# A change to a kernel

A Trainium2 kernel in raw Bass. Each change is traced through the code before it is run; then its result is given, and at the end why.

## The inputs

From the reference program:

~~~python
D_MODEL = 1024
BATCH = 1
SEQ = 1024
DEPTH = 1
DEC_BATCH = 8
DEC_SEQ = 1
PAST_LEN = 2048
PAGE_SIZE = 128
NSA_H = 8
NSA_G = 2
NSA_HPG = NSA_H // NSA_G
HD = 64
ROT_DIM = HD // 4
ROPE_THETA = 500000.0
CMP_BLOCK = 32
CMP_STRIDE = 16
CMP_HID = 128
SLC_BLOCK = 64
N_SEL = 16
SLC_QBLOCK = 64
WINDOW = 512
WIN_QBLOCK = 128
ML_H = 4
ML_D = 128
ML_W = ML_H * ML_D
CONV_W = 4
MLSTM_CHUNK = 64
MEM_T = 256
MEM_H = 4
MEM_HD = 128
MEM_W = MEM_H * MEM_HD
N_BRANCH = 3
BRANCH_W = 512
FFN_HID = -(-8 * D_MODEL // (3 * 256)) * 256
EPS = 1e-6
IN_WIDTHS = (NSA_H * HD, 3 * NSA_H, 2 * NSA_G * HD, 2 * NSA_G * HD, 2 * NSA_G * HD,
             ML_W, ML_W, ML_H, ML_H, MEM_W, N_BRANCH * D_MODEL)
IN_W = sum(IN_WIDTHS)
F32 = jnp.float32
kernel_name = 'hybrid_nsa_mlstm_memory_decoder_step'
~~~

The reference program's inputs, by name, type and shape:

~~~text
x_prompt: float32 [1, 1024, 1024]
x_sample: float32 [8, 1, 1024]
cache_kv_cmp: float32 [160, 128, 2, 2, 64]
cache_kv_slc: float32 [160, 128, 2, 2, 64]
cache_kv_win: float32 [8, 512, 2, 2, 64]
cache_kv_mem: float32 [8, 256, 4, 2, 128]
state_C: float32 [8, 4, 128, 128]
state_n: float32 [8, 4, 128]
state_m: float32 [8, 4]
state_conv: float32 [8, 3, 512]
page_table: int32 [8, 16]
mem_prompt: float32 [1, 256, 1024]
norm_mix: float32 [1024]
w_in: float32 [1024, 5920]
q_norm: float32 [64]
k_norm_cmp: float32 [64]
k_norm_slc: float32 [64]
k_norm_win: float32 [64]
cmp_pe: float32 [32, 2, 64]
cmp_w1: float32 [2, 2048, 128]
cmp_b1: float32 [2, 128]
cmp_w2: float32 [2, 128, 64]
conv_w: float32 [4, 512]
conv_b: float32 [512]
w_ml_q: float32 [4, 128, 128]
w_ml_k: float32 [4, 128, 128]
w_ml_v: float32 [4, 128, 128]
b_igate: float32 [4]
b_fgate: float32 [4]
ml_norm: float32 [4, 128]
norm_mem: float32 [1024]
w_mem_kv: float32 [1024, 1024]
mem_q_norm: float32 [128]
mem_k_norm: float32 [128]
w_branch: float32 [3, 512, 1024]
w_out: float32 [1024, 1024]
norm_ffn: float32 [1024]
w_ffn_in: float32 [1024, 5632]
w_ffn_out: float32 [2816, 1024]
~~~

## The kernel

This version passes the check below. Parts that the changes do not touch are left out, as marked.

~~~python
from contextlib import ExitStack
import numpy as np
import concourse.bass as bass
from concourse import mybir
F32 = mybir.dt.float32
FR = mybir.dt.float32r
I32 = mybir.dt.int32
ALU = mybir.AluOpType
ACT = mybir.ActivationFunctionType
AX = mybir.AxisListType
P = 128
D = 1024
KT = D // P
S = 1024
QT = S // P
B = 8
T = S + B
TT = QT + 1
# ... lines 19 to 22 left out
H, G, HPG, HD = 8, 2, 4, 64
# ... lines 24 to 28 left out
MH, MD = 4, 128
L = 128
NCK = S // L
# ... lines 32 to 40 left out
def constant_table():
# ... lines 42 to 50 left out
    put("ident", p == f)
# ... lines 52 to 111 left out
def high(nc, hi, x):
    return nc.scalar.activation(hi, x, ACT.Copy)
# ... lines 114 to 122 left out
        ins = nc.tensor.matmul(out, wl, xh, start=False, stop=(last and k == n - 1))
    return ins
def build(nc, I, O):
    top = ExitStack()
    Stage.retired = []
    with top:
# ... lines 129 to 131 left out
        brT, brR = pair(nc, top, "brT", [P, 12, T])
        ps = top.enter_context(nc.psum_tensor("ps", [P, 8, 512], F32))
        M = dict(nc=nc, I=I, O=O, cst=cst, x2=x2, xnT=xnT, brT=brT, ps=ps)
# ... lines 135 to 137 left out
        M.update(x2R=x2R, xnR=xnR, brR=brR)
# ... lines 139 to 162 left out
def stage_norm(M):
    nc, I, cst, x2, xnT, ps, c = (M[k] for k in ("nc", "I", "cst", "x2", "xnT", "ps", "c"))
# ... lines 165 to 167 left out
    with Stage(nc, "norm") as st:
# ... lines 169 to 171 left out
        gm = st.sb("gain", [P, 2, KT])
# ... lines 173 to 181 left out
        with st.block() as block:
# ... lines 183 to 207 left out
            def _(act):
                def scale(g):
                    lo, hi = groups[g]
                    act.wait_ge(rooted, g + 1)
                    for t in range(lo, hi):
                        if t % 2:
                            nc.scalar.activation(X(t), X(t), ACT.Copy, scale=rs[:, t:t + 1]).then_inc(scaled_a, 1)
# ... lines 215 to 227 left out
            def _(dve):
                def store(t):
                    for kk in range(2):
# ... lines 231 to 236 left out
                        gain = gm[:, 0 if t < TT else 1, 4 * kk:4 * kk + 4]
                        nc.vector.tensor_tensor(dst, src, bc(gain, 2, w), ALU.mult).then_inc(stored, 1)
# ... lines 239 to 259 left out
            def _(pe):
                pe.wait_ge(in_c, 16)
                pe.wait_ge(in_g, 32)
                nc.tensor.transpose(ps[:, 4, 0:2 * KT], gr[:, :], c("ident")[0:2 * KT, 0:2 * KT]).then_inc(g_turned, 1)
                n = 0
                for t in range(NT):
# ... lines 266 to 269 left out
                    for kk in range(2):
                        if n >= 4:
                            pe.wait_ge(stored, n - 3)
                        for a in range(4):
                            k = 4 * kk + a
                            ins = nc.tensor.transpose(ps[:, n % 4, a * P:(a + 1) * P],
                                                      X(t)[:, k * P:(k + 1) * P], c("ident"))
# ... lines 277 to 282 left out
def stage_ml_proj(M):
    nc, I, O, xnT, brT, ps, c = (M[k] for k in ("nc", "I", "O", "xnT", "brT", "ps", "c"))
    row = M["row"]
    uT, sigo, cT = brT[:, 0:4, :], brT[:, 4:8, :], brT[:, 8:12, :]
    NOUT = 8 * NB3
    with Stage(nc, "mlp") as st:
# ... lines 289 to 309 left out
        g_cleared, g_high, g_low, gated, g_kept, g_added = (
            sem(n) for n in ("g_cleared", "g_high", "g_low", "gated", "g_kept", "g_added"))
# ... lines 312 to 314 left out
        with st.block() as block:
# ... lines 316 to 341 left out
            def _(pe):
                n = 0
                for j in range(8):
# ... lines 345 to 358 left out
                    if j == 0:
                        pe.wait_ge(in_small, 16 * 8)
                        for h in range(MH):
                            ins = nc.tensor.transpose(ps[:, 6, h * 24:(h + 1) * 24],
                                                      sc[:, h * P:(h + 1) * P], c("ident")[0:24, 0:24])
                        ins.then_inc(st_turned, 1)
                    if j == 3:
# ... lines 366 to 368 left out
                        for b in range(NB3):
# ... lines 370 to 375 left out
                            ins.then_inc(gated, 1)
                    if j == 4:
                        pe.wait_ge(g_added, NB3)
                        pe.wait_ge(kept, 4 * NB3)
                        for h in range(MH):
                            ins = nc.tensor.transpose(ps[0:11, 7, h * P:(h + 1) * P],
                                                      uT[:, h, S - 3:T], c("ident"))
                        ins.then_inc(tl_turned, 1)
            @block.scalar
            def _(act):
# ... lines 386 to 393 left out
                for j in range(8):
# ... lines 395 to 400 left out
                    for b in range(NB3):
# ... lines 402 to 411 left out
                        nc.scalar.activation(dst, ps[:, n % 6, 0:BLK],
                                             ACT.Copy if j < 4 else ACT.Sigmoid).then_inc(kept, 1)
                        n += 1
                    if j == 3:
                        for b in range(NB3):
                            act.wait_ge(gated, b + 1)
                            for q, name in enumerate(("ig", "lf")):
                                ins = nc.scalar.activation(row(name)[0:MH, tok(b)],
                                                           ps[at_low[q]:at_low[q] + MH, 6 + b % 2, 0:BLK], ACT.Copy)
# ... lines 421 to 478 left out
def stage_mlstm(M):
    nc, I, O, brT, ps, c = (M[k] for k in ("nc", "I", "O", "brT", "ps", "c"))
    row = M["row"]
    uT, sigo, cT = brT[:, 0:4, :], brT[:, 4:8, :], brT[:, 8:12, :]
    with Stage(nc, "ml") as st:
        qT = st.sb("qT", [P, MH, T])
        kT = st.sb("kT", [P, MH, T])
        ktm = brT[:, 0:4, 0:S].rearrange("p h (c e) -> p c h e", e=MD)
        va = st.sb("va", [P, NCK, MH, MD + 1])
# ... lines 488 to 490 left out
        tok = st.sb("tok", [P, NCK, 4, MH])
        m0 = st.sb("m0", [MH, B])
        gain = st.sb("gain", [P, MH])
        mS = st.sb("mS", [MH, B])
        with Stage(nc, "mlq") as s2:
# ... lines 496 to 506 left out
            with s2.block() as block:
                @block.sync
                def _(sp):
                    sp.dma_start(m0[:, :], I["state_m"].rearrange("b h -> h b"),
                                 allow_slow_non_contiguous=True).then_inc(in_m, 16)
                    sp.dma_start(gain[:, :], I["ml_norm"].rearrange("h e -> e h"),
# ... lines 513 to 523 left out
                def _(pe):
# ... lines 525 to 535 left out
                    for t in range(NCK):
# ... lines 537 to 555 left out
                    for t in range(NCK):
# ... lines 557 to 564 left out
                    for t in range(NCK):
                        ins = nc.tensor.transpose(ps[:, 6 + t // 4, t % 4 * P:(t % 4 + 1) * P],
                                                  row("stack")[:, t * L:(t + 1) * L], c("ident"))
# ... lines 568 to 575 left out
                def _(act):
# ... lines 577 to 581 left out
                    for h in range(MH):
                        for i in range(2):
                            for b in range(NB3):
                                act.wait_ge(projected, n + 1)
                                nc.scalar.activation((qT if i == 0 else kT)[:, h, b * BLK:(b + 1) * BLK],
                                                     ps[:, n % 6, 0:BLK], ACT.Copy,
                                                     scale=MD ** -0.5 if i == 0 else 1.0).then_inc(kept, 1)
                                n += 1
                    for t in range(NCK):
                        act.wait_ge(projected, n + 1)
                        nc.scalar.activation(va[:, t, :, 0:MD], ps[:, n % 6, :].rearrange("p (h e) -> p h e", h=MH),
                                             ACT.Copy).then_inc(kept, 1)
                        n += 1
                    act.wait_ge(projected, n + 1)
                    nc.scalar.activation(vs[:, :, :].rearrange("p h e -> p (h e)"), ps[0:B, n % 6, :],
                                         ACT.Copy).then_inc(kept, 1)
                    n += 1
                    act.wait_ge(projected, n + 1)
                    nc.scalar.activation(vsT[:, :, :].rearrange("p h e -> p (h e)"), ps[:, n % 6, 0:MH * B],
                                         ACT.Copy).then_inc(kept, 1)
# ... lines 602 to 607 left out
                    for t in range(NCK):
                        act.wait_ge(projected, n + 1)
                        nc.scalar.activation(ktm[:, t, :, :], ps[:, n % 6, :].rearrange("p (h e) -> p h e", h=MH),
                                             ACT.Copy).then_inc(kept, 1)
                        n += 1
                @block.vector
                def _(dve):
# ... lines 615 to 636 left out
                    chain.link(dve, nc.vector.tensor_tensor(
                        ch(stack, 32)[:, 1:, :], ch(mr, 0)[:, 0:NCK - 1, L - 1:L].to_broadcast([MH, NCK - 1, L]),
                        ch(mm, 0)[:, 1:, :], ALU.subtract))
                    chain.link(dve, nc.vector.tensor_tensor(
                        ch(stack, 64), ch(stack, 0), ch(mm, 0)[:, :, L - 1:L].to_broadcast([MH, NCK, L]),
# ... lines 642 to 644 left out
                    chain.link(dve, nc.vector.tensor_tensor(
                        sm[:, 0, 1:NCK], ch(mr, 0)[:, 0:NCK - 1, L - 1], ch(mm, 0)[:, 1:, L - 1], ALU.subtract))
# ... lines 647 to 653 left out
                    for a in range(4):
                        ins = nc.vector.tensor_tensor(dg[:, a, :, :], bc(sm[:, a, :], 1, MH),
                                                      bc(c("ident")[0:MH, 0:MH], 2, B), ALU.mult)
                        ins.then_inc(diag, 1)
                    nc.vector.memset(tmp[:, 0:1], 0.0).then_inc(rows_ready, 1)
                    for t in range(0, NCK, 4):
# ... lines 660 to 666 left out
        mlstm_chunks(M, st, qT, kT, ktm, va, bcs, tok, gain)
        mlstm_sample(M, st, qT, kT, vs, vsT, bcs, gain)
def mlstm_chunks(M, st, qT, kT, ktm, va, bcs, tok, gain):
    nc, I, O, brT, ps, c = (M[k] for k in ("nc", "I", "O", "brT", "ps", "c"))
    row = M["row"]
    sigo, Htm = brT[:, 4:8, 0:S], brT[:, 8:12, 0:S].rearrange("p h (c e) -> p h c e", e=MD)
    N, VE = NCK * 2, MD + 1
    with Stage(nc, "mlc") as s2:
# ... lines 675 to 684 left out
        ss = s2.sb("ss", [P, NCK, MH])
        junk = s2.sb("junk", [P, 2, 2, MD])
        sem = s2.sem
        (prep, scored, masked, weighed, wready, kready, read, done_pe, interk, numbered, stated, squared, meaned,
         rooted, normed, turned, gated, out) = (
            sem(n) for n in ("prep", "scored", "masked", "weighed", "wready", "kready", "read", "done_pe",
                             "interk", "numbered", "stated", "squared", "meaned", "rooted", "normed", "turned",
                             "gated", "out"))
# ... lines 693 to 695 left out
        with s2.block() as block:
            @block.tensor
            def _(pe):
# ... lines 699 to 711 left out
                def second(n):
                    t, p, i = n // 2, n % 2, n % 2
                    bank = lambda k, j: ps[:, 2 * k + i, j * VE:(j + 1) * VE]
                    if n >= 2:
                        pe.wait_ge(interk, n - 1)
# ... lines 717 to 732 left out
                first(0)
                for n in range(N):
                    if n + 1 < N:
                        first(n + 1)
                    second(n)
# ... lines 738 to 747 stand in the diff
            def _(pool):
                def root(t):
                    pool.wait_ge(meaned, t + 1)
                    m = mean[:, t % 2, :]
                    nc.gpsimd.tensor_tensor(m, m, c("mhalf").to_broadcast([P, MH]), ALU.pow).then_inc(rooted, 1)
                for n in range(N):
# ... lines 754 to 762 left out
                root(NCK - 2)
                root(NCK - 1)
            @block.scalar
            def _(act):
# ... lines 767 to 776 left out
                for n in range(N):
# ... lines 778 to 788 left out
                    for j in range(2):
                        ins = nc.scalar.activation(inter[:, i, j, :], ps[:, 2 + i, j * VE:(j + 1) * VE], ACT.Copy,
                                                   scale=tok[:, t, 1, 2 * p + j:2 * p + j + 1])
                    ins.then_inc(interk, 1)
                    if n >= 2:
                        square(n - 2)
                square(N - 2)
                square(N - 1)
            @block.vector
            def _(dve):
                chain.link(dve, nc.vector.tensor_copy(selm[:, :, :],
                                                      bc(c("ident")[0:MH, 0:MH], 2, P)))
# ... lines 801 to 816 left out
                def average(t):
                    d, m = den[:, t % 3, :], mean[:, t % 2, :]
                    dve.wait_ge(squared, 2 * t + 2)
                    chain.link(dve, nc.vector.scalar_tensor_tensor(m, ss[:, t, :], 1.0 / MD, d, ALU.mult, ALU.mult))
                    chain.link(dve, nc.vector.tensor_tensor(m, m, d, ALU.mult))
                    nc.vector.tensor_scalar(m, m, EPS, None, ALU.add).then_inc(meaned, 1)
# ... lines 823 to 830 left out
                    dve.wait_ge(weighed, n + 1)
                    if n >= 2:
                        dve.wait_ge(done_pe, n - 1)
                    nc.vector.tensor_tensor(wT[:, i, :, :], wgt[:, i, :, :], pairs(ps[:, i, 2 * L:4 * L]),
                                            ALU.mult).then_inc(wready, 1)
                def gate(n):
# ... lines 837 to 843 stand in the diff
                for n in range(N):
                    t, p, i = n // 2, n % 2, n % 2
                    if n + 1 < N:
                        mask(n + 1)
                    dve.wait_ge(done_pe, n + 1)
                    for j in range(2):
# ... lines 850 to 853 left out
                    dve.wait_ge(interk, n + 1)
# ... lines 855 to 857 left out
                                            inter[:, i, :, :], ALU.add).then_inc(numbered, 1)
                    if n + 1 < N:
                        weigh(n + 1)
                    if p == 1:
                        divisor(t)
                        if t >= 2:
# ... lines 864 to 875 stand in the diff
                w1 = M["x2"][:, :, :].rearrange("p t d -> p (t d)")[:, 0:4096].rearrange(
                    "p (c r h) -> p c r h", c=2, r=16)
                for cc in range(2):
                    sp.dma_start(w1[:, cc, :, :], I["cmp_w1"][cc].rearrange("(r q) h -> q r h", q=P)).then_inc(in_w1, 16)
                late = M["x2"][:, :, :].rearrange("p t d -> p (t d)")[:, LATE:]
# ... lines 881 to 888 left out
                sp.wait_ge(stated, N + 1)
# ... lines 890 to 901 left out
        ins = nc.tensor.matmul(ps[:, 7, cc:cc + 1], w1[:, cc, r, :], pe_[:, cc, r:r + 1], start=(r == 0), stop=(r == 15))
    return ins
def mlstm_sample(M, st, qT, kT, vs, vsT, bcs, gain):
    nc, I, O, brT, ps, c = (M[k] for k in ("nc", "I", "O", "brT", "ps", "c"))
    sigo = brT[:, 4:8, S:T]
    HB = MH * B
    with Stage(nc, "mls") as s2:
# ... lines 909 to 923 left out
        X0 = brT[:, :, :].rearrange("p k t -> p (k t)")[:, 8 * T:8 * T + NPG * 256]
# ... lines 925 to 933 left out
        with s2.block() as block:
# ... lines 935 to 974 left out
            def _(pe):
                cmp_bias(nc, ps, cw1, cpe, 0, 8)
                pe.wait_ge(selr, 1)
                for b in range(B):
                    if b == 2:
                        pe.wait_ge(n_in, 64)
                        nc.tensor.transpose(ps[:, 0, 0:HB], n0[:, :], c("ident")[0:HB, 0:HB]).then_inc(nturn, 1)
# ... lines 982 to 999 left out
                nc.tensor.transpose(ps[0:HB, 6, 0:P], nT[:, :, :].rearrange("p h b -> p (h b)"),
                                    c("ident")).then_inc(oth, 1)
                cmp_bias(nc, ps, cw1, cpe, 20, 28)
            @block.vector
            def _(dve):
                P1 = lambda x: x.rearrange("p (h b) -> p h b", h=MH)
                dve.wait_ge(cleared, 2)
                for r in (0, LO):
                    chain.link(dve, nc.vector.tensor_copy(sel[r:r + B, :, :],
                                                          bc(c("ident")[r:r + B, r:r + B], 2, P)))
# ... lines 1010 to 1060 left out
                chain.link(dve, nc.vector.tensor_tensor(hT[:, :, :], hT[:, :, :], bc(gain[:, :], 2, B), ALU.mult))
# ... lines 1062 to 1074 left out
def stage_tok_proj(M, A):
    nc, I, O, xnT, brT, x2, ps, memT, c = (M[k] for k in ("nc", "I", "O", "xnT", "brT", "x2", "ps", "memT", "c"))
# ... lines 1077 to 1100 left out
    with Stage(nc, "tok") as st:
# ... lines 1102 to 1131 left out
        in_g, meaned, sqrted, rooted, kready, mready, gated, mkept = (
            sem(n) for n in ("in_g", "meaned", "sqrted", "rooted", "kready", "mready", "gated", "mkept"))
# ... lines 1134 to 1145 left out
        with st.block() as block:
# ... lines 1147 to 1225 left out
            def _(act):
# ... lines 1227 to 1251 left out
                for n, (g, t) in enumerate(steps):
                    act.wait_ge(projected, n + 1)
                    m = B if t == QT else P
                    if g in TOK_X:
# ... lines 1256 to 1260 left out
                        nc.scalar.activation(dst, part, ACT.Copy).then_inc(kept, 1)
# ... lines 1262 to 1268 left out
                    if (g, t) == (4, 1):
                        for cc in range(2):
                            for tt in range(2):
                                nc.scalar.activation(kvm5[:, tt, :, cc, :], ps[:, mem_bank(cc, tt), :].rearrange(
                                    "p (h d) -> p h d", h=XH), ACT.Copy).then_inc(mkept, 1)
# ... lines 1274 to 1278 left out
                    if (g, t) == (5, 5):
                        act.wait_ge(kept, xlast[GATES] + 1)
                        nc.scalar.activation(gk[:, :, 0:24], gk[:, :, 0:24], ACT.Sigmoid).then_inc(gated, 1)
# ... lines 1282 to 1356 left out
def stage_turn(M, A):
    nc, I, O, ps, c = (M[k] for k in ("nc", "I", "O", "ps", "c"))
# ... lines 1359 to 1361 left out
    with Stage(nc, "turn") as st:
# ... lines 1363 to 1383 left out
        with st.block() as block:
# ... lines 1385 to 1390 left out
            def _(pe):
                for n, (kind, r, half) in enumerate(items):
# ... lines 1393 to 1396 left out
                    for a in range(4):
# ... lines 1398 to 1402 left out
                        ins = nc.tensor.transpose(ps[0:m, n % 4, a * P:(a + 1) * P], src, c("ident"))
# ... lines 1404 to 1423 left out
                for g in range(G):
                    ins = nc.tensor.transpose(ps[0:HD, 1, g * 64:g * 64 + NC], ko[:, g, :],
                                              c("ident")[0:NC, 0:NC])
                ins.then_inc(kturn, 1)
            @block.scalar
            def _(act):
                for n, (kind, r, half) in enumerate(items):
# ... lines 1431 to 1433 left out
                    elif n % 2 == 0:
                        act.wait_ge(turned, n + 1)
                        for dst, rows in rows_x(n):
                            ins = nc.scalar.activation(dst, rows, ACT.Copy)
# ... lines 1438 to 1483 left out
def stage_cmp_prompt(M, A):
    nc, ps, c = (M[k] for k in ("nc", "ps", "c"))
    q, gk, kc2, vc2, acc = (A[k] for k in ("q", "gk", "kc2", "vc2", "acc"))
    HP = H // 2
    with Stage(nc, "cmp") as st:
# ... lines 1489 to 1503 left out
        with st.block() as block:
            @block.tensor
            def _(pe):
                def turn(i):
                    if i >= 2:
                        pe.wait_ge(qkept, i - 1)
                    for pr in range(HP):
                        ins = nc.tensor.transpose(ps[:, i % 2, pr * P:(pr + 1) * P],
                                                  q[:, i, pr * P:(pr + 1) * P], c("ident"))
# ... lines 1513 to 1523 left out
                def turn_p(i):
# ... lines 1525 to 1529 left out
                    for pr in range(HP):
                        ins = nc.tensor.transpose(ps[:, 4 + i % 2, pr * P:(pr + 1) * P],
                                                  p_[:, i % 2, 2 * pr:2 * pr + 2, :].rearrange("p h n -> p (h n)"),
                                                  c("ident"))
# ... lines 1534 to 1558 left out
            def _(act):
                def keep_q(i):
# ... lines 1561 to 1563 left out
                    nc.scalar.activation(qT[:, i % 2, :, :].rearrange("p h q -> p (h q)"), ps[:, i % 2, :],
                                         ACT.Copy).then_inc(qkept, 1)
                def keep_p(i):
# ... lines 1567 to 1569 left out
                    nc.scalar.activation(pT[:, i % 2, :, :].rearrange("p h q -> p (h q)"), ps[:, 4 + i % 2, :],
                                         ACT.Copy).then_inc(pkept, 1)
# ... lines 1572 to 1575 left out
                high(nc, idr[:, :], c("ident")).then_inc(neg_set, 1)
# ... lines 1577 to 1590 left out
            def _(dve):
# ... lines 1592 to 1616 left out
                def use(i):
                    dve.wait_ge(attended, i + 1)
                    nc.vector.tensor_tensor(
                        acc[:, :, i * P:(i + 1) * P].rearrange("p a (b d) -> p a b d", b=2),
# ... lines 1621 to 1634 left out
def stage_slc_win(M, A):
    nc, ps, c, brT = (M[k] for k in ("nc", "ps", "c", "brT"))
    qr, gk, kvsw, kT, acc = (A[k] for k in ("qr", "gk", "kvsw", "kT", "acc"))
# ... lines 1638 to 1656 left out
    with Stage(nc, "att") as st:
# ... lines 1658 to 1668 left out
        zeroed, qkept, scored, maxed, exped, pturned, pkept_a, pkept_v, attended, used, oturned, okept = (
            sem(n) for n in ("zeroed", "qkept", "scored", "maxed", "exped", "pturned", "pkept_a", "pkept_v",
                             "attended", "used", "oturned", "okept"))
# ... lines 1672 to 1677 left out
        def keep(eng, m, u):
            kind, a, n = items[m]
            bank = ps[0:HD, 4 + m % 2, :]
            if kind == "q":
                heads = lambda x, rows: x[rows, a % 2, HPG * n:HPG * (n + 1), :].rearrange("p h q -> p (h q)")
                hi = heads(qA, slice(0, HD))
                if eng is nc.scalar:
                    eng.wait_ge(pturned, m + 1)
                    for rows in (slice(HD, P), slice(0, HD)):
                        ins = nc.scalar.activation(heads(qA, rows), bank, ACT.Copy, scale=-(HD ** -0.5))
# ... lines 1688 to 1701 left out
            if by_act[m]:
                nc.scalar.activation(dst, src, ACT.Copy).then_inc(pkept_a, 1)
# ... lines 1704 to 1706 left out
        with st.block() as block:
# ... lines 1708 to 1713 left out
            def _(pe):
# ... lines 1715 to 1728 left out
                def turn_q(m):
                    _, i, g = items[m]
                    for h in range(HPG):
                        ins = nc.tensor.transpose(ps[0:HD, 4 + m % 2, h * P:(h + 1) * P],
                                                  qr[:, i, (HPG * g + h) * HD:(HPG * g + h + 1) * HD], c("ident"))
                    ins.then_inc(pturned, 1)
                def products(u):
                    pe.wait_ge(exped, u + 1)
                    for m in range(first_item[u], first_item[u + 1]):
# ... lines 1738 to 1742 left out
                        for b in range(n):
                            ins = nc.tensor.transpose(ps[:, 4 + m % 2, b * P:(b + 1) * P],
                                                      p_[:, u % 2, (a + b) * P:(a + b + 1) * P], c("ident"))
                        ins.then_inc(pturned, 1)
                def attend(u):
                    i, h, br = units[u]
                    g = h // HPG
# ... lines 1750 to 1757 stand in the diff
                        ins = nc.tensor.matmul(ps[:, 6 + u % 2, 0:P], pT[:, u % 2, b * P:(b + 1) * P],
                                               kv, start=(b == 0), stop=(b == hi - lo - 1))
                    ins.then_inc(attended, 1)
                def turn_out(i):
                    pe.wait_ge(used, (i + 1) * 2 * H)
# ... lines 1763 to 1770 stand in the diff
                scores(0)
                scores(1)
                for u in range(NU):
                    if u + 2 < NU:
                        scores(u + 2)
                    products(u)
# ... lines 1777 to 1783 left out
            def _(pool):
                pchain.link(pool, nc.gpsimd.memset(minus[:, :], -1.0))
                for u in range(NU):
# ... lines 1787 to 1789 left out
                    if u >= 4:
                        pool.wait_ge(used, u - 3)
                    gate = gk[:, i, (1 + br) * H + h:(1 + br) * H + h + 1]
                    pchain.link(pool, nc.gpsimd.tensor_tensor(f[:, k:k + 1], sm[:, k:k + 1], minus[:, :], ALU.pow))
                    nc.gpsimd.tensor_tensor(f[:, k:k + 1], f[:, k:k + 1], gate, ALU.mult).then_inc(shared, 1)
            @block.scalar
# ... lines 1796 to 1803 stand in the diff
                    i, h, br = units[u]
                    act.wait_ge(maxed, u + 1)
                    if u >= 2:
                        act.wait_ge(pturned, first_item[u - 1])
                    lo, hi = keys(u)
                    n = (hi - lo) * P
                    if u >= 4:
                        act.wait_ge(used, u - 3)
                    src = ps[:, 2 * (u % 2):2 * (u % 2) + 2, :].rearrange("p b n -> p (b n)")[:, 0:n]
                    nc.scalar.activation(p_[:, u % 2, 0:n], src, ACT.Exp, scale=-1.0,
                                         bias=mx[:, u % 4:u % 4 + 1], accum_out=sm[:, u % 4:u % 4 + 1]
                                         ).then_inc(exped, 1)
                exponentials(0)
                for u in range(NU):
                    if u + 1 < NU:
                        exponentials(u + 1)
                    for m in range(first_item[u], first_item[u + 1]):
                        keep(nc.scalar, m, u)
                    if u % (2 * H) == 2 and u > 2 * H:
                        out(act, u // (2 * H) - 1)
                out(act, QT - 1)
            @block.vector
            def _(dve):
                def maximum(u):
                    i, h, br = units[u]
                    lo, hi = keys(u)
                    n = (hi - lo) * P
                    s = ps[:, 2 * (u % 2):2 * (u % 2) + 2, :].rearrange("p b n -> p (b n)")
                    dve.wait_ge(scored, u + 1)
# ... lines 1833 to 1839 left out
                def use(u):
# ... lines 1841 to 1844 left out
                    o = acc[:, h // 2, i * P + (h % 2) * HD:i * P + (h % 2 + 1) * HD]
# ... lines 1846 to 1862 left out
def stage_mem_prompt(M, A):
    nc, O, ps, c, brT = (M[k] for k in ("nc", "O", "ps", "c", "brT"))
# ... lines 1865 to 1867 left out
    with Stage(nc, "mem") as st:
        qT = st.sb("qT", [P, 2, XH, P])
        p_ = brT[:, 0:2, :].rearrange("p a t -> p (a t)")[:, 0:2 * XH * XT].rearrange("p (b h n) -> p b h n", b=2, h=XH)
# ... lines 1871 to 1877 left out
        turned, qkept, scored, maxed, exped, normed, pturned, pkept_a, pkept_v, attended, okept = (
            sem(n) for n in ("turned", "qkept", "scored", "maxed", "exped", "normed", "pturned", "pkept_a",
                             "pkept_v", "attended", "okept"))
# ... lines 1881 to 1884 left out
        with st.block() as block:
# ... lines 1886 to 1917 left out
            def _(pe):
                for t in range(NK):
                    for h in range(XH):
                        ins = nc.tensor.transpose(ps[:, t, h * P:(h + 1) * P], kvm[:, t, h * 256:h * 256 + XD],
                                                  c("ident"))
                    ins.then_inc(kturned, 1)
                def turn(i):
                    if i:
                        pe.wait_ge(qkept, i)
                    for h in range(XH):
                        ins = nc.tensor.transpose(ps[:, 7, h * P:(h + 1) * P], mq[:, i, h * XD:(h + 1) * XD],
                                                  c("ident"))
# ... lines 1930 to 1937 left out
                def turn_p(i):
# ... lines 1939 to 1942 left out
                    for h in range(XH):
                        for k in range(NK):
                            a = (h % 2) * NK + k
                            ins = nc.tensor.transpose(ps[:, 4 + h // 2, a * P:(a + 1) * P],
                                                      p_[:, i % 2, h, k * P:(k + 1) * P], c("ident"))
                        if h % 2 == 1:
                            ins.then_inc(pturned, 1)
                def attend(i):
                    pe.wait_ge(pkept_a, i + 1)
                    pe.wait_ge(pkept_v, i + 1)
                    if i:
                        pe.wait_ge(okept, i)
# ... lines 1955 to 1975 left out
            def _(act):
                def keep_q(i):
# ... lines 1978 to 1980 left out
                    nc.scalar.activation(qT[:, i % 2, :, :].rearrange("p h q -> p (h q)"), ps[:, 7, :],
                                         ACT.Copy).then_inc(qkept, 1)
                for t in range(NK):
                    act.wait_ge(kturned, t + 1)
                    nc.scalar.activation(kmT[:, :, t * P:(t + 1) * P],
                                         ps[:, t, :].rearrange("p (h q) -> p h q", h=XH), ACT.Copy).then_inc(kkept, 1)
# ... lines 1987 to 1994 left out
                def keep_p(i):
# ... lines 1996 to 1998 left out
                    nc.scalar.activation(pT[:, i % 2, 0:2, :, :].rearrange("p h k q -> p (h k q)"),
                                         ps[:, 4, :], ACT.Copy).then_inc(pkept_a, 1)
# ... lines 2001 to 2014 left out
            def _(dve):
# ... lines 2016 to 2029 left out
                def out(i):
                    dve.wait_ge(attended, i + 1)
                    nc.vector.tensor_copy(brT[:, 8:12, i * P:(i + 1) * P],
                                          ps[:, 6, :].rearrange("p (a q) -> p a q", a=4)).then_inc(okept, 1)
# ... lines 2034 to 2052 left out
def stage_attention(M):
    nc, x2, brT, memT = (M[k] for k in ("nc", "x2", "brT", "memT"))
# ... lines 2055 to 2058 left out
    with Stage(nc, "a") as st:
# ... lines 2060 to 2067 left out
        A["kmT"] = brT[:, 2, 0:1024].rearrange("p (h t) -> p h t", h=XH)
        A["acc"] = brT[:, 0:4, 0:S]
# ... lines 2070 to 2087 left out
def stage_s_prep(M, A):
    nc, I, ps, c = (M[k] for k in ("nc", "I", "ps", "c"))
    with Stage(nc, "sp") as st:
# ... lines 2091 to 2093 left out
        with st.block() as block:
# ... lines 2095 to 2098 left out
            def _(pe):
                idb = c("ident")[0:B, 0:B]
# ... lines 2101 to 2150 left out
def stage_s_compress(M):
    nc, I, ps, c = (M[k] for k in ("nc", "I", "ps", "c"))
# ... lines 2153 to 2155 left out
    brT = M["brT"][:, :, :].rearrange("p k t -> p (k t)")
# ... lines 2157 to 2160 left out
    VE = EARLY * HD
    with Stage(nc, "sc") as st:
        X_ = st.sb("X", [P, 2, NPG * 256])
        X = lambda b: X_[:, (b - 1) % 2, :] if b else brT[:, 8 * T:8 * T + NPG * 256]
# ... lines 2165 to 2169 left out
        kcT = brT[0:HD, 0:B * G * NCS].rearrange("p (n q) -> p n q", q=NCS)
        sq = brT[:, 2048:2048 + B * G * HD].rearrange("p (n d) -> p n d", d=HD)
# ... lines 2172 to 2181 left out
        (loaded, padded, in_w, biased, w_low, turned, x_high, x_low, hid, activated, outp, okept,
         kmean, kroot, knorm, kturn, kdone, out_v, stored) = (
            sem(n) for n in ("loaded", "padded", "in_w", "biased", "w_low", "turned", "x_high",
                             "x_low", "hid", "activated", "outp", "okept", "kmean", "kroot", "knorm", "kturn",
# ... lines 2186 to 2200 left out
        with st.block() as block:
            @block.sync
            def _(sp):
# ... lines 2204 to 2216 left out
                sp.wait_ge(okept, B)
# ... lines 2218 to 2226 left out
            def _(pe):
                def fill(f):
# ... lines 2229 to 2234 left out
                    for g in range(G):
                        for j in range(4):
                            at = (4 * k + j) * 256 + g * 128
                            ins = nc.tensor.transpose(ps[:, 2 * (f % 2) + g, j * P:(j + 1) * P],
                                                      X(b)[:, at:at + 128], c("ident"))
# ... lines 2240 to 2255 left out
                def project(b):
# ... lines 2257 to 2259 left out
                    if b >= 2:
                        pe.wait_ge(okept, b - 1)
# ... lines 2262 to 2266 left out
                def turn_k(lo, hi):
                    for n in range(lo, hi):
                        ins = nc.tensor.transpose(ps[0:HD, n // 4, (n % 4) * P:(n % 4 + 1) * P], ko[:, n, :],
                                                  c("ident"))
# ... lines 2271 to 2335 left out
            def _(dve):
# ... lines 2337 to 2341 left out
                def out(b):
                    if b == 0:
                        dve.wait_ge(M["n_out"], 64)
                    dve.wait_ge(outp, b + 1)
                    o4 = ps[:, 6 + b % 2, 0:4 * HD].rearrange("p (c g d) -> p c g d", c=2, g=2)
                    nc.vector.tensor_copy(vc[:, b, :, :], o4[:, 1])
                    nc.vector.tensor_copy(ko[:, 2 * b:2 * b + 2, :], o4[:, 0]).then_inc(okept, 1)
# ... lines 2349 to 2351 left out
                def norm(n, lo, hi):
                    dve.wait_ge(okept, hi // 2)
# ... lines 2354 to 2399 left out
def stage_s_select(M, A):
    nc, ps, c = (M[k] for k in ("nc", "ps", "c"))
    kcT, vc, qcS, gT, oacc, selneg = (A[k] for k in ("kcT", "vc", "qcS", "gT", "oacc", "selneg"))
    NB, R = PAST // 64 + 1, B * H
    with Stage(nc, "ss") as st:
# ... lines 2405 to 2421 left out
        with st.block() as block:
# ... lines 2423 to 2442 left out
            def _(pe):
# ... lines 2444 to 2451 left out
                nc.tensor.transpose(ps[0:R, 1, 0:NCS], sT[:, :], c("ident")[0:NCS, 0:NCS]).then_inc(sturned, 1)
                pe.wait_ge(normed, 1)
                nc.tensor.transpose(ps[0:NCS, 2, 0:R], p_[:, :], c("ident")[0:R, 0:R]).then_inc(pturned, 1)
# ... lines 2455 to 2504 left out
def stage_s_attend(M, A):
    nc, I, ps, c, brT = (M[k] for k in ("nc", "I", "ps", "c", "brT"))
# ... lines 2507 to 2518 left out
    with Stage(nc, "sa") as st:
# ... lines 2520 to 2547 left out
        bank = lambda f: ps[:, (0, 1, 2, 7)[f % 4], :]
# ... lines 2549 to 2552 left out
        def keep(eng, f):
# ... lines 2554 to 2560 left out
            if f % 2 == 0:
                nc.scalar.activation(dst, bank(f), ACT.Copy).then_inc(kept_a, 1)
# ... lines 2563 to 2569 left out
        with st.block() as block:
# ... lines 2571 to 2584 left out
            def _(pe):
                def turn(u):
                    k, b = units[u]
                    wait_rows(pe, u)
                    for j in range(fills_of[k]):
# ... lines 2590 to 2594 left out
                        for a in range(4):
                            src = (pages[:, b % 2, 0, (4 * j + a) * P:(4 * j + a + 1) * P] if k == "slc"
                                   else rows_of(u)[:, j * 1024 + a * 256:j * 1024 + a * 256 + P])
                            ins = nc.tensor.transpose(bank(f)[:, a * P:(a + 1) * P], src, c("ident"))
# ... lines 2599 to 2616 left out
                def turn_p(u):
# ... lines 2618 to 2623 left out
                    for t in range(full):
                        ins = nc.tensor.transpose(ps[:, 5, t * nh:(t + 1) * nh], s_[0:nh, u % 2, t * P:(t + 1) * P],
                                                  c("ident")[0:nh, 0:nh])
                    if k != "mem":
                        ins = nc.tensor.transpose(ps[0:1, 5, full * nh:(full + 1) * nh],
                                                  s_[0:nh, u % 2, full * P:full * P + 1], c("ident")[0:nh, 0:nh])
# ... lines 2630 to 2674 left out
                for b in range(B):
                    nc.tensor.transpose(ps[:, 0, b * H:(b + 1) * H], oacc[:, b, :], c("ident")[0:H, 0:H])
                    ins = nc.tensor.transpose(ps[:, 1, b * XH:(b + 1) * XH], om[:, b, :], c("ident")[0:XH, 0:XH])
                ins.then_inc(oturned, 1)
            @block.scalar
            def _(act):
# ... lines 2681 to 2690 left out
                def keep_p(u):
# ... lines 2692 to 2696 left out
                    if k == "mem":
                        nc.scalar.activation(pT[:, u % 2, 0:full * nh], ps[:, 5, 0:full * nh], ACT.Copy).then_inc(pkept, 1)
                    else:
                        nc.scalar.activation(pT[:, u % 2, 0:full * nh], ps[:, 5, 0:full * nh], ACT.Copy)
                        nc.scalar.activation(pT[32 * (b // 2):32 * (b // 2) + 1, u % 2, full * nh:(full + 1) * nh],
                                             ps[0:1, 5, full * nh:(full + 1) * nh], ACT.Copy).then_inc(pkept, 1)
# ... lines 2703 to 2822 left out
    I, w = M["I"], merge_first(M)
# ... lines 2824 to 2835 left out
def stage_merge(M):
    nc, I, xnT, brT, ps, x2 = (M[k] for k in ("nc", "I", "xnT", "brT", "ps", "x2"))
# ... lines 2838 to 2846 left out
    with Stage(nc, "mg") as st:
# ... lines 2848 to 2863 left out
        projected, gated, merged, w_high, w_low, x_high, x_low, b_high, b_low = (
            sem(n) for n in ("projected", "gated", "merged", "w_high", "w_low", "x_high", "x_low", "b_high",
# ... lines 2866 to 2868 left out
        with st.block() as block:
# ... lines 2870 to 2913 left out
            def _(act):
# ... lines 2915 to 2922 left out
                def split_b(n, b):
                    high(nc, bh[:, :, tok(b)], brT[:, 4 * n:4 * n + 4, tok(b)]).then_inc(b_high, 1)
# ... lines 2925 to 2935 left out
                for s, (l, b) in enumerate(steps):
# ... lines 2937 to 2940 left out
                    nc.scalar.activation(sg[:, s % 2, :], ps[:, s % 4, 0:BLK], ACT.Sigmoid).then_inc(gated, 1)
# ... lines 2942 to 2950 left out
            def _(dve):
# ... lines 2952 to 2961 left out
                def split_b(n, b):
                    dve.wait_ge(b_high, NB3 * n + b + 1)
                    low(nc, brR[:, 4 * n:4 * n + 4, tok(b)], brT[:, 4 * n:4 * n + 4, tok(b)], bh[:, :, tok(b)]).then_inc(b_low, 1)
# ... lines 2965 to 2975 left out
                for s, (l, b) in enumerate(steps):
                    n, j = loads[l]
                    dve.wait_ge(gated, s + 1)
# ... lines 2979 to 2993 left out
class OutTail:
# ... lines 2995 to 2997 left out
        self.gain, self.ss = st.sb("gain", [P, KT]), st.sb("ss", [P, TT])
# ... lines 2999 to 3037 left out
                ins = self.nc.tensor.transpose(self.M["ps"][:, 4 + n % 4, a * P:a * P + m],
                                               self.xs[0:m, u % 2, k * P:(k + 1) * P],
                                               self.M["c"]("ident")[0:m, 0:m])
            ins.then_inc(self.turned, 1)
    def store(self, dve, u):
        t, m = self.rows(u)
        for kk in range(2):
# ... lines 3045 to 3047 left out
            self.nc.vector.tensor_tensor(self.M["xnT"][:, 4 * kk:4 * kk + 4, t * P:t * P + m], part,
                                         bc(self.gain[:, 4 * kk:4 * kk + 4], 2, m), ALU.mult).then_inc(self.stored, 1)
def stage_out(M, N):
    nc, I, xnT, ps, x2, c = (M[k] for k in ("nc", "I", "xnT", "ps", "x2", "c"))
    mixT = M["mixT"]
    with Stage(nc, "out") as st:
# ... lines 3054 to 3076 left out
        with st.block() as block:
            @block.sync
            def _(sp):
# ... lines 3080 to 3086 left out
                sp.dma_start(N.gain[:, :], I["norm_ffn"].rearrange("(k p) -> p k", p=P),
                             allow_slow_non_contiguous=True).then_inc(N.in_g, 16)
# ... lines 3089 to 3130 left out
            def _(act):
# ... lines 3132 to 3138 left out
                nc.scalar.activation(ms[:, :, 0:B], mixh[:, :, S:T].bitcast(F32), ACT.Copy).then_inc(ms_high, 1)
# ... lines 3140 to 3143 left out
                for u in range(TT - 1):
                    N.square(act, u, junk[:, :])
                    if u == 5:
                        act.wait_ge(projected, TT)
                        act.wait_ge(N.stored, 2 * 4)
                        high(nc, xh[:, :, 0:BLK], xnT[:, :, 0:BLK]).then_inc(M["f_x"], 1)
            @block.vector
            def _(dve):
# ... lines 3152 to 3179 left out
                dve.wait_ge(N.in_g, 16)
# ... lines 3181 to 3190 left out
def stage_ffn(M, N):
    nc, I, O, xnT, brT, ps, x2 = (M[k] for k in ("nc", "I", "O", "xnT", "brT", "ps", "x2"))
# ... lines 3193 to 3195 left out
    with Stage(nc, "ff") as st:
# ... lines 3197 to 3223 left out
        with st.block() as block:
# ... lines 3225 to 3300 left out
            def _(act):
# ... lines 3302 to 3307 left out
                for b in range(1, NB3):
                    act.wait_ge(N.stored, 2 * (7 if b == 1 else TT))
# ... lines 3310 to 3385 left out
def stage_tail(M):
    nc = M["nc"]
    with Stage(nc, "tl") as tl:
        N = OutTail(M, tl)
# ... lines 3390 to 3410 left out
def kernel(**inputs):
# ... lines 3412 to 3414 left out
    arrays, I, O = {}, {}, {}
# ... lines 3416 to 3420 left out
        I[name] = nc.dram_tensor(f"in_{name}", a.shape, mybir.dt.from_np(a.dtype), kind="ExternalInput").ap()
    for name, shape in OUT_SHAPES:
        O[name] = nc.dram_tensor(f"out_{name}", shape, F32, kind="ExternalOutput").ap()
# ... lines 3424 to 3426 left out
~~~

## The check

Each version is built for the chip and then run in the instruction-level simulator with its race detector on. The run must end, and the outputs must be finite and agree with the reference within bounds. A version can fail by a data race, a semaphore race, a deadlock, NaN or inf, wrong values, a read of memory that it has not written, or a refusal by the build. The simulator fills memory that was never written with NaN and refuses most reads of bytes that still belong to an earlier tile. The race detector takes semaphore waits and drains, with what follows from them, as order. Queue order serves between TensorE's matmuls and transposes, except in the row-tile case below; on another engine it does not order a compute instruction's write after an earlier compute instruction's read, whatever the distance. It also counts as data races, when nothing orders them, two engines on one PSUM bank and 32-partition quadrant, reads included; two matmuls from different row tiles of one tiling mode into one bank and quadrant; and two Pool instructions in which different Q7 cores both read or both write the same 16 partitions, the cores being counted from each operand's start partition. A wait on an engine's compute instruction covers its earlier compute instructions. Most reads of SBUF or PSUM bytes last written under another tensor's name are refused, padding included.

## Change 1, to the kernel above

~~~diff
--- before.py
+++ after.py
@@ -738,10 +738,12 @@
                 for n, (half, h) in enumerate(tail):
                     if h == 0:
                         pe.wait_ge(normed, 4 * (half + 1))
-                    if n >= 2:
-                        pe.wait_ge(gated, n - 1)
+                    if n == 2:
+                        pe.wait_ge(interk, N)
+                    if n >= 4:
+                        pe.wait_ge(gated, n - 3)
                     for a in range(4):
-                        ins = nc.tensor.transpose(ps[:, n % 2, a * P:(a + 1) * P],
+                        ins = nc.tensor.transpose(ps[:, n % 4, a * P:(a + 1) * P],
                                                   Htm[:, h, 4 * half + a, :], c("ident"))
                     ins.then_inc(turned, 1)
             @block.gpsimd
@@ -837,7 +839,7 @@
                     half, h = tail[n]
                     dve.wait_ge(turned, n + 1)
                     dst = sigo[:, h, half * 512:(half + 1) * 512]
-                    nc.vector.scalar_tensor_tensor(dst, ps[:, n % 2, :], gain[:, h:h + 1], dst,
+                    nc.vector.scalar_tensor_tensor(dst, ps[:, n % 4, :], gain[:, h:h + 1], dst,
                                                    ALU.mult, ALU.mult).then_inc(gated, 1)
                 mask(0)
                 weigh(0)
@@ -864,12 +866,11 @@
                             norm(t - 2)
                         if t >= 1:
                             average(t - 1)
+                average(NCK - 1)
+                gate(0)
                 norm(NCK - 2)
-                average(NCK - 1)
-                for n in range(4):
-                    gate(n)
                 norm(NCK - 1)
-                for n in range(4, 8):
+                for n in range(1, 8):
                     gate(n)
             @block.sync
             def _(sp):
@@ -1750,8 +1751,6 @@
                     wait_kept(pe, first_item[u + 1])
                     if u >= 2:
                         pe.wait_ge(used, u - 1)
-                    if u % 2 and u > 2 * H:
-                        pe.wait_ge(okept, (u - 1) // (2 * H))
                     lo, hi = keys(u)
                     for b in range(hi - lo):
                         kv = kvsw[:, lo + b, br * 256 + g * 128:br * 256 + (g + 1) * 128]
@@ -1763,8 +1762,8 @@
                     if i:
                         pe.wait_ge(okept, i)
                     for a in range(4):
-                        ins = nc.tensor.transpose(ps[:, 7, a * P:(a + 1) * P], acc[:, a, i * P:(i + 1) * P],
-                                                  c("ident"))
+                        ins = nc.tensor.transpose(ps[:, 6 + a // 2, (1 + a % 2) * P:(2 + a % 2) * P],
+                                                  acc[:, a, i * P:(i + 1) * P], c("ident"))
                     ins.then_inc(oturned, 1)
                 turn_q(0)
                 turn_q(1)
@@ -1796,8 +1795,9 @@
             def _(act):
                 def out(act, i):
                     act.wait_ge(oturned, i + 1)
-                    nc.scalar.activation(brT[:, 0:4, i * P:(i + 1) * P],
-                                         ps[:, 7, :].rearrange("p (a q) -> p a q", a=4), ACT.Copy).then_inc(okept, 1)
+                    nc.scalar.activation(brT[:, 0:4, i * P:(i + 1) * P].rearrange("p (k a) q -> p k a q", k=2),
+                                         ps[:, 6:8, P:3 * P].rearrange("p k (a q) -> p k a q", a=2),
+                                         ACT.Copy).then_inc(okept, 1)
                 for m in range(2):
                     keep(nc.scalar, m, 0)
                 def exponentials(u):
~~~

### Trace

1. The diff, hunk by hunk.
 - `mlstm_chunks`, PE tail: the transposes rotate over banks 0-3 instead of 0-1. There is a new `interk >= N` wait at n == 2, and the `gated` wait moves from n >= 2 to n >= 4.
 - DVE `gate`: reads bank `n % 4`.
 - DVE ending: the order becomes average(7), gate(0), norm(6), norm(7), gates 1-7.
 - `stage_slc_win`, PE `attend`: the `okept` wait for odd u is removed.
 - `turn_out`: the four transposes go to banks 6 and 7, columns 128:384, instead of all of bank 7.
 - ACT `out`: reads banks 6 and 7, columns 128:384, in one activation.

2. Tail banks. N = 16 and NCK = 8.
 - The printed reader of banks 2 and 3 is ACT: `ps[:, 2 + i, j * VE:(j + 1) * VE]`, followed by `ins.then_inc(interk, 1)`, 16 increments in all. Does transpose 2 or 3 overtake one of those reads? `pe.wait_ge(interk, N)` at n == 2 needs all 16, and n == 3 follows on the same queue.
 - Reuse: n = 4 writes bank 0 after `gated >= 1`, which is gate(0). n = 5 needs 2, n = 6 needs 3 and n = 7 needs 4. Each is the gate that read the same bank, `(n - 4) % 4 == n % 4`, so the rotation is closed.
 - The first use of banks 0 and 1 (n = 0, 1) is placed as before.

3. Could the new DVE order deadlock?
 - In the loop at t = 7 the calls are norm(5), then average(6), so six norms are issued. Transpose 0 needs `normed >= 4`, so `turned` reaches 1 and gate(0) can run before norm(6).
 - Transpose n = 4 needs `normed >= 8`, hence norm(7), and `gated >= 1`. Both come from DVE work that waits only on `turned >= 1` and on Pool's roots.
 - Pool's root(7) needs `meaned >= 8`, which average(7) now supplies earlier. average(7) needs `squared >= 16`, and ACT reaches square(15) after the loop. No cycle appears in the printed lines.

4. Does average(7) overwrite a live `mean` slot?
 - It writes slot 7 % 2 = 1. norm(5), issued earlier on DVE, was the last user of slot 1, and norm(6) still needs slot 0.
 - Queue order does not order a DVE write after an earlier read, so a wait is needed. `chain.link(dve, nc.vector.scalar_tensor_tensor(m, ss[:, t, :], ...))` in average(6) comes between the two. Its body is unseen, but average's second instruction reads the m that the first wrote, so the link must wait on completion. That wait covers norm(5) too.
 - `den` is indexed by t % 3, so t = 6 and t = 7 are apart. The reorder holds on the printed lines.

5. Shapes of the attention hunk.
 - `turn_out`: a = 0, 1 go to bank 6, columns 128:256 and 256:384. a = 2, 3 go to bank 7, same columns.
 - `out` reads `[P, 2, 2, 128]` and writes brT blocks (k a) = 0..3, which matches. Columns 0:128 stay with `attend`, so no bytes overlap.
 - A `start=True` matmul in the same bank clears written-bits, not data, as the Trainium skill's PSUM page states, so the transposed values would survive. The operands are legal.

6. Disjoint columns are not enough: the same page says that two engines on one bank and quadrant collide even on different columns, a TensorE write against a ScalarE read included. The check counts that as a data race. So what now orders `attend` against `out`?
 - There are 2H = 16 units per i. Formerly `if u % 2 and u > 2 * H: pe.wait_ge(okept, (u - 1) // (2 * H))` made attend(17) wait for `okept >= 1`, which is out(0). Since out(0) waits `oturned >= 1`, turn_out(0) must precede attend(17) on PE, or the passing version would have hung. The exact call sites in the PE loop are left out.
 - out(0) is issued by ACT at u = 18 (`u % (2 * H) == 2 and u > 2 * H`), after exponentials(19) and the keeps of unit 18.

7. attend(17) after the change.
 - It writes bank 7, all 128 partitions, columns 0:128. Its remaining waits are `wait_kept(pe, first_item[18])` and `used >= 16`.
 - Unit 17's item is kept by DVE in its iteration 17, and whatever ACT keeps up to unit 17 comes before out(0). `used >= 16` is use(15) and earlier on DVE. Neither covers out(0).
 - Could `products` supply the order? products(18) waits `exped >= 19` and products(19) waits `exped >= 20`. exponentials(18) and exponentials(19) are both issued before out(0). The first `exped` value that covers out(0) is 21, which products(20) needs.
 - Could an unseen wait in `scores` supply it? Nothing printed shows one. If it waits for the exponentials that free its banks, scores(20) would need only exponentials(18).
 - So attend(17) on PE and out(0) on ACT meet in bank 7 with nothing printed ordering them.

8. Bank 6 lost its separation as well.
 - Even units write `ps[:, 6 + u % 2, 0:P]` with u % 2 = 0 and never had an `okept` wait, because `out` used to read bank 7 only. attend(18) writes bank 6, waits `used >= 17` and the keeps of unit 18, and may overlap out(0), which now reads bank 6.

9. The write side is exposed too. turn_out(0) waits `used >= 16`, which covers use(15). If attend(16) precedes it on the queue, use(16) on DVE may still be reading bank 6 while the transposes enter that bank. The placement is unprinted, so this one is only possible. The same pattern recurs at each i up to 6.

10. Weighing. The mlstm half closes through `interk >= N`, the `gated` counts and the chain. The attention half takes out the one wait that kept `attend` off the bank ACT is reading, and widens that reading to both banks. No value is corrupted by address and nothing there can hang, so the first complaint should be a PSUM bank conflict between TensorE and ScalarE (attend(17) or attend(18) against out(0)), with DVE's use(16) against turn_out(0) possibly reported sooner. Either is the same kind of fault. The remaining doubt is an unseen wait in the omitted PE loop lines.

Verdict before the run: it fails with a data race (chance of passing: 5 in 100).

### Result

The version failed with a data race.

~~~text
PsumBankConflict: PSUM bank conflict (core 0): DVE READ(ps) and the earlier PE WRITE(ps) both use PSUM bank 6, partitions 0-31, and nothing orders them: the earlier instruction is PE instruction #4388 and engine DVE is only synchronized with PE instructions through #4386.
Prior Instruction I-8997 :  PE Matmult out=[dt.float32@ps_set+3328:[[4096, 128], [1, 128]]] in=[dt.float32@cst_set:[[1394, 128], [1, 128]], dt.float32@brT_set+1032:[[12384, 128], [1, 128]]] start_tensor_calc=True stop_tensor_calc=True is_transpose=True tile_size=(128, 128) tile_position=(0, 0) 
Current Instruction I-13089 : DVE TensorScalarPtr wait:S[att_used]>=16 out=[dt.float32@brT_set+128:[[12384, 128], [1, 64]]] in=[dt.float32@ps_set+3136:[[4096, 128], [1, 64]], dt.float32@att_f_set:[[4, 128], [1, 1]], dt.float32@brT_set+128:[[12384, 128], [1, 64]]] op0=AluOpType.mult reverse0=False op1=AluOpType.add reverse1=False apply_transpose=False is_tensor_scalar_addr=False is_scalar_tensor_tensor=True is_tensor_tensor_scan=False negate_second_output=False  update:S[att_used]++1
~~~

## Trying a fix

Step 9's possible race occurs: #4388 is `turn_out(0)`, a = 1, in bank 6, and the DVE reader is `use(16)`, ordered only through #4386. `turn_out` must wait for that use. Steps 7 and 8 remain: restoring `attend`'s `okept` wait orders both banks through the queue.

~~~diff
--- before.py
+++ after.py
@@ -1752,4 +1752,6 @@
                     if u >= 2:
                         pe.wait_ge(used, u - 1)
+                    if u % 2 and u > 2 * H:
+                        pe.wait_ge(okept, (u - 1) // (2 * H))
                     lo, hi = keys(u)
                     for b in range(hi - lo):
@@ -1759,5 +1761,5 @@
                     ins.then_inc(attended, 1)
                 def turn_out(i):
-                    pe.wait_ge(used, (i + 1) * 2 * H)
+                    pe.wait_ge(used, min((i + 1) * 2 * H + 1, NU))
                     if i:
                         pe.wait_ge(okept, i)
~~~

`used >= 17` puts `use(16)` before the transposes, and `okept >= 1` puts `out(0)` before `attend(17)` and, by queue order, `attend(18)`. The cap at NU serves the last call. The new risk is a deadlock, but the message has `use(16)` depending on PE only through #4386, ahead of the transposes, so a cycle is unlikely. A fault hidden later in the run is the remaining doubt. Chance of passing: 89 in 100.

The patched version passed the check.

The run confirms that the new counts let the build and the simulator pass without deadlock; the patched version was not run on a chip. The two edits were tried together, so neither is proven alone. The raised count needs each `turn_out(i)` but the last to follow `attend(16 * (i + 1))` on the PE queue. Those call sites are left out; the message shows this order for i = 0, and for the other calls it rests on the run ending without a deadlock. The patch cures the fault and keeps the split over banks 6 and 7. It gives up the removal of the `okept` wait, so `attend(17)` cannot overlap `out(0)`, and the transposes also wait for `use(16)`.

## Why change 1 failed

The deciding rule is bank × 32-partition quadrant, disjoint columns included, from the check and the Trainium skill's PSUM page. That page reports PSUM_COLLISION and wrong read data for accesses that overlap in time, so a chip is exposed too wherever the two meet. Before the change all four transposes went to bank 7, whose last reader, `use(15)`, the count of 16 covers; the `okept` wait then kept `attend(17)` off that bank until `out(0)` had read it.

The trace in hindsight. Steps 6 and 9 decided it: disjoint columns do not separate engines, and `used` >= 16 covers `use(15)` and earlier but not `use(16)`. Step 9 rests on the left-out placement of `turn_out`; the message settles that the read is unordered with the transposes.

Step 10 is false in "the first complaint should be a PSUM bank conflict between TensorE and ScalarE": it was PE against DVE, which the step allowed only as "possibly reported sooner".

The `attend(17)` and `attend(18)` faults against `out(0)`, which steps 7 and 8 infer from the printed lines, were not reported. The patched version has neither, since `okept` is waited on again before `attend(17)` and `attend(18)` follows it on the queue. The tail rotation and reorder, resting partly on unseen `chain.link`, stay in the patched version, which passed the simulator.

To carry over. When a change spreads a result over another PSUM bank, even into free columns, check that the waits order it against every access by another engine to that bank and the same 32-partition quadrant, those before it and those after it. Here a count of 16 covered the old bank's reader and missed the new one's.
